# Gate-table products moved from fp32 to split fp16 one-hots, with each gate's two halves packed in one 32-bit word

A Trainium2 kernel in raw Bass, reviewed for correctness before it was run.

## The reference

~~~python
import math
import jax, jax.numpy as jnp
from jax import lax
import numpy as np
D_MODEL = 1024
BATCH = 1
SEQ = 512
DEPTH = 1
DEC_BATCH = 1
DEC_SEQ = 256
PAST_LEN = 128
GRID_W = 64
EPS = 1e-6
POOL_WIDTH = D_MODEL // 2
POOL_WINDOWS = (2, 4, 8, 16)
POOL_GROUPS = len(POOL_WINDOWS)
POOL_GROUP_DIM = POOL_WIDTH // POOL_GROUPS
HEAD_DIM = 64
N_Q_HEADS = 8
N_KV_HEADS = 2
GQA_GROUP = N_Q_HEADS // N_KV_HEADS
ATTN_WIDTH = N_Q_HEADS * HEAD_DIM
KV_WIDTH = N_KV_HEADS * HEAD_DIM
MIX_WIDTH = POOL_WIDTH + ATTN_WIDTH
IN_WIDTH = POOL_WIDTH + ATTN_WIDTH + 2 * KV_WIDTH
ROPE_HALF = HEAD_DIM // 2
ROPE_THETA = 10000.0
ATTN_SCALE = 1.0 / math.sqrt(HEAD_DIM)
Q_BLOCK = 128
PEER_HEADS = 8
PEER_NKEYS = 128
PEER_EXPERTS = PEER_NKEYS * PEER_NKEYS
PEER_KEY_DIM = 256
PEER_HALF = PEER_KEY_DIM // 2
PEER_TOPK = 16
PEER_CHUNK = 128
kernel_name = "hymba_pool_gqa_peer_encoder"
def rms_norm(x, g):
    xf = x.astype(jnp.float32)
    y = xf * lax.rsqrt(jnp.mean(xf * xf, axis=-1, keepdims=True) + EPS)
    return (y * g.astype(jnp.float32)).astype(x.dtype)
def axial_rope_angles(n):
    rows = n // GRID_W
    row = jnp.repeat(jnp.arange(rows, dtype=jnp.float32), GRID_W)
    col = jnp.tile(jnp.arange(GRID_W, dtype=jnp.float32), rows)
    inv = 1.0 / (ROPE_THETA ** (jnp.arange(0, ROPE_HALF, 2, dtype=jnp.float32) / ROPE_HALF))
    return row[:, None] * inv, col[:, None] * inv
def rotate(xh, ang):
    a, b = jnp.split(xh, 2, axis=-1)
    c = jnp.cos(ang)[None, :, None, :]
    s = jnp.sin(ang)[None, :, None, :]
    return jnp.concatenate([a * c - b * s, a * s + b * c], axis=-1)
def apply_axial_rope(x, ang_r, ang_c):
    xf = x.astype(jnp.float32)
    return jnp.concatenate([rotate(xf[..., :ROPE_HALF], ang_r),
                            rotate(xf[..., ROPE_HALF:], ang_c)], axis=-1)
def pool_mixer(xp, pool_w, pool_scale):
    b, n, _ = xp.shape
    xf = xp.astype(jnp.float32)
    cs = jnp.concatenate([jnp.zeros((b, 1, POOL_WIDTH), jnp.float32),
                          jnp.cumsum(xf, axis=1)], axis=1)
    t = jnp.arange(n)
    outs = []
    for gi, w in enumerate(POOL_WINDOWS):
        lo = jnp.clip(t - w // 2, 0, n)
        hi = jnp.clip(t + (w - w // 2), 0, n)
        sl = slice(gi * POOL_GROUP_DIM, (gi + 1) * POOL_GROUP_DIM)
        csg = cs[..., sl]
        mean = (csg[:, hi] - csg[:, lo]) / (hi - lo).astype(jnp.float32)[None, :, None]
        outs.append((mean - xf[..., sl]) @ pool_w[gi].astype(jnp.float32))
    return (jnp.concatenate(outs, axis=-1) * pool_scale.astype(jnp.float32)).astype(xp.dtype)
def gqa_attention(zq, zk, zv, q_norm_g, k_norm_g):
    b, n, _ = zq.shape
    q = zq.reshape(b, n, N_Q_HEADS, HEAD_DIM)
    k = zk.reshape(b, n, N_KV_HEADS, HEAD_DIM)
    v = zv.reshape(b, n, N_KV_HEADS, HEAD_DIM).astype(jnp.float32)
    ang_r, ang_c = axial_rope_angles(n)
    q = apply_axial_rope(rms_norm(q, q_norm_g), ang_r, ang_c) * ATTN_SCALE
    k = apply_axial_rope(rms_norm(k, k_norm_g), ang_r, ang_c)
    nb = n // Q_BLOCK
    qb = q.reshape(b, nb, Q_BLOCK, N_KV_HEADS, GQA_GROUP, HEAD_DIM).transpose(1, 0, 2, 3, 4, 5)
    def block_fn(qblk):
        s = jnp.einsum('bqkgd,bskd->bkgqs', qblk, k)
        p = jax.nn.softmax(s, axis=-1)
        return jnp.einsum('bkgqs,bskd->bqkgd', p, v)
    o = lax.map(block_fn, qb)
    return o.transpose(1, 0, 2, 3, 4, 5).reshape(b, n, ATTN_WIDTH).astype(zq.dtype)
def peer_ffn(xn, wq, subkeys, u, v):
    b, n, d = xn.shape
    xt = xn.reshape(-1, PEER_CHUNK, d)
    sk = subkeys.astype(jnp.float32)
    def chunk_fn(xc):
        q = (xc @ wq).astype(jnp.float32).reshape(PEER_CHUNK, PEER_HEADS, 2, PEER_HALF)
        s = jnp.einsum('chpe,hpke->chpk', q, sk)
        sv, si = lax.top_k(s, PEER_TOPK)
        comb = (sv[:, :, 0, :, None] + sv[:, :, 1, None, :]).reshape(PEER_CHUNK, PEER_HEADS, PEER_TOPK * PEER_TOPK)
        cv, ci = lax.top_k(comb, PEER_TOPK)
        i1 = jnp.take_along_axis(si[:, :, 0], ci // PEER_TOPK, axis=-1)
        i2 = jnp.take_along_axis(si[:, :, 1], ci % PEER_TOPK, axis=-1)
        e = i1 * PEER_NKEYS + i2
        g = jax.nn.softmax(cv, axis=-1)
        hid = jnp.einsum('cd,chkd->chk', xc, u[e], preferred_element_type=jnp.float32)
        a = jax.nn.gelu(hid, approximate=False) * g
        out = jnp.einsum('chk,chkd->cd', a, v[e].astype(jnp.float32))
        return out.astype(xc.dtype)
    return lax.map(chunk_fn, xt).reshape(b, n, d)
def encoder_layer(x, norm1_g, w_in, pool_w, pool_scale, q_norm_g, k_norm_g, w_out,
                  norm2_g, peer_wq, peer_subkeys, peer_u, peer_v):
    h = rms_norm(x, norm1_g)
    z = h @ w_in
    zp = z[..., :POOL_WIDTH]
    zq = z[..., POOL_WIDTH:POOL_WIDTH + ATTN_WIDTH]
    zk = z[..., POOL_WIDTH + ATTN_WIDTH:POOL_WIDTH + ATTN_WIDTH + KV_WIDTH]
    zv = z[..., POOL_WIDTH + ATTN_WIDTH + KV_WIDTH:]
    mix = jnp.concatenate([pool_mixer(zp, pool_w, pool_scale),
                           gqa_attention(zq, zk, zv, q_norm_g, k_norm_g)], axis=-1)
    x = x + mix @ w_out
    x = x + peer_ffn(rms_norm(x, norm2_g), peer_wq, peer_subkeys, peer_u, peer_v)
    return x
def setup_inputs(seed: int = 0) -> dict:
    key = jax.random.key(seed)
    ks = jax.random.split(key, 15)
    f32 = jnp.float32
    nrm = lambda k, shape, s: jax.random.normal(k, shape, f32) * s
    return {
        "x_prompt": nrm(ks[0], (BATCH, SEQ, D_MODEL), 1.0),
        "x_sample": nrm(ks[1], (DEC_BATCH, DEC_SEQ, D_MODEL), 1.0),
        "norm1_g": 1.0 + nrm(ks[2], (DEPTH, D_MODEL), 0.02),
        "w_in": nrm(ks[3], (DEPTH, D_MODEL, IN_WIDTH), D_MODEL ** -0.5),
        "pool_w": nrm(ks[4], (DEPTH, POOL_GROUPS, POOL_GROUP_DIM, POOL_GROUP_DIM), POOL_GROUP_DIM ** -0.5),
        "pool_scale": 1.0 + nrm(ks[5], (DEPTH, POOL_WIDTH), 0.02),
        "q_norm_g": 1.0 + nrm(ks[6], (DEPTH, HEAD_DIM), 0.02),
        "k_norm_g": 1.0 + nrm(ks[7], (DEPTH, HEAD_DIM), 0.02),
        "w_out": nrm(ks[8], (DEPTH, MIX_WIDTH, D_MODEL), MIX_WIDTH ** -0.5),
        "norm2_g": 1.0 + nrm(ks[9], (DEPTH, D_MODEL), 0.02),
        "peer_wq": nrm(ks[10], (DEPTH, D_MODEL, PEER_HEADS * PEER_KEY_DIM), D_MODEL ** -0.5),
        "peer_subkeys": nrm(ks[11], (DEPTH, PEER_HEADS, 2, PEER_NKEYS, PEER_HALF), PEER_HALF ** -0.5),
        "peer_u": nrm(ks[12], (DEPTH, PEER_EXPERTS, D_MODEL), D_MODEL ** -0.5),
        "peer_v": nrm(ks[13], (DEPTH, PEER_EXPERTS, D_MODEL), PEER_HEADS ** -0.5),
    }
def reference(x_prompt, x_sample, norm1_g, w_in, pool_w, pool_scale, q_norm_g, k_norm_g,
              w_out, norm2_g, peer_wq, peer_subkeys, peer_u, peer_v):
    y_prompt = x_prompt
    y_sample = x_sample
    for l in range(DEPTH):
        params = (norm1_g[l], w_in[l], pool_w[l], pool_scale[l], q_norm_g[l], k_norm_g[l],
                  w_out[l], norm2_g[l], peer_wq[l], peer_subkeys[l], peer_u[l], peer_v[l])
        y_prompt = encoder_layer(y_prompt, *params)
        y_sample = encoder_layer(y_sample, *params)
    return (y_prompt, y_sample)
_drawn_inputs = setup_inputs
def setup_inputs(seed=0):
    import zlib
    import numpy as np
    out = dict(_drawn_inputs(seed))
    spreads = {}
    factors = {'norm1_g': 2.779, 'pool_scale': 8.216, 'q_norm_g': 8.0, 'k_norm_g': 8.0, 'norm2_g': 21.362}
    for name, (base, spread) in spreads.items():
        noise = np.random.default_rng([zlib.crc32(name.encode()), seed]).standard_normal(out[name].shape)
        drawn = base * np.exp(spread * noise) if base else spread * noise
        out[name] = __import__('jax').numpy.asarray(drawn.astype(out[name].dtype))
    for name, factor in factors.items():
        out[name] = (out[name] * factor).astype(out[name].dtype)
    return out
~~~

## The kernel before

This version passed the check below.

Parts that the change does not touch are left out, as marked.

~~~python
import numpy as np
from contextlib import ExitStack
import concourse.bass as bass
from concourse import mybir
P = 128
D = 1024
KD = D // P
SEQ_TILES = ((0, 4), (4, 2))
TT = 6
TOK = TT * P
HALF = TOK // 2
WC = 256
N_WIN, N_WOUT, HEADS = 5, 4, 8
N_W = N_WIN + N_WOUT + HEADS
QK = 640
K_COL, V_COL, POOL_COL = 512, 640, 768
ZW = 1280
NK = 128
TOPK = 16
EPS = 1e-6
LOWEST = -3.4028234663852886e38
GRID_W, ROPE_HALF, ROPE_THETA = 64, 32, 10000.0
WINDOWS = (2, 4, 8, 16)
DT = 4
NDEN, NSPA = DT * P, (TT - DT) * P
BLK = 32
NBLK = NDEN // BLK
SG = 4
NG_DEN = NDEN // SG
REACH = max(WINDOWS) // 2
BW = P + 2 * REACH
CH = 8
RING = 6
DOTS = 2 * NK
SBUF0 = 16512
ITEMS = 2 * DOTS
PARTS = 8 * 15
def group_slab(g):
    return 8 + g * 105 // NG_DEN
def topk_slab(q):
    return 4 + q * 76 // PARTS
def dots_by(e):
    return min(5 * max(min(e - 6, 75), 0) // 3 + 11 * max(e - 81, 0) // 4, 243)
def items_by(e):
    return min(ITEMS, dots_by(NK - 1) + (ITEMS - dots_by(NK - 1)) * max(e - 1, 0) // 124)
def slab_at(i):
    return (NK - CH + i) % NK
GELU_LATE = min(e for e in range(NK) if items_by(e) >= DOTS) + 2
class Steps:
    def __init__(self, eng, sem):
        self.eng, self.sem, self.n = eng, sem, 0
    def did(self, instruction):
        instruction.then_inc(self.sem, 1)
        self.n += 1
        return self.n
    def settle(self):
        self.eng.wait_ge(self.sem, self.n)
    def step(self, instruction):
        self.did(instruction)
        self.settle()
    def rewind(self):
        self.settle()
        self.eng.sem_inc(self.sem, -self.n)
        self.n = 0
def build(nc, io):
    F32, F32R, U32 = mybir.dt.float32, mybir.dt.float32r, mybir.dt.uint32
    ALU, ACT, AX = mybir.AluOpType, mybir.ActivationFunctionType, mybir.AxisListType
    ds = bass.ds
    ctx = ExitStack()
    with ctx:
        def sb(name, words, dt=F32):
            return ctx.enter_context(nc.sbuf_tensor(name, [P, words], dt))
        def sem(name):
            return ctx.enter_context(nc.semaphore(name))
        def at(name, word, words, dt=F32):
            return nc.alloc_sbuf_tensor_at(name, [P, words], dt, offset=SBUF0 + 4 * word)
        FTh_ = at("feat_hi", 0, 6144, F32R)
        FTl_ = at("feat_lo", 6144, 6144, F32R)
        Wr_ = at("w_raw", 12288, 4096)
        Wh_ = at("w_hi", 16384, 4096, F32R)
        Wl_ = at("w_lo", 20480, 4096, F32R)
        A_ = at("arena_a", 24576, 17664)
        B_ = at("arena_b", 42240, 5760)
        KV_ = at("keys_values", 48000, 3840, F32R)
        KP_ = at("keys_padded", 24576 + 2048, 3072, F32R)
        vecs = at("vecs", 51840, 20)
        ident = at("ident", 51864, P)
        iota = at("iota", 51992, P)
        poolw = at("poolw", 52120, 4 * P)
        st = at("stats", 52632, 384)
        iu = at("index_u32", 53016, 192, U32)
        iu2 = at("topk_u32", 24576 + 9728, 512, U32)
        SP_ = at("sparse", 48000, 3840)
        eidx_ = at("expert_ids", 48000 + 2816, 256, U32)
        ring_a, ring_b, ring_c = at("ring_a", 4096, 2048), at("ring_b", 6144 + 4096, 2048), at("ring_c", 16384, 2048)
        ua_hi, ua_lo = at("ua_hi", 24576 + 13312, 1024, F32R), at("ua_lo", 24576 + 14336, 1024, F32R)
        vh_ = at("v_hi_slots", 24576 + 4096, 4096, F32R)
        vla_, vlb_ = at("v_lo_slots_a", 24576 + 8192, 2048, F32R), at("v_lo_slots_b", 24576 + 15360, 2048, F32R)
        Gb_ = at("gates_b", 0, 4096)
        yf_ = at("y_final", 6144, 4096)
        ps = ctx.enter_context(nc.psum_tensor("ps", [P, 8, 512], F32))
        def view(buf, at, *shape):
            n = int(np.prod(shape))
            v = buf[:, at:at + n]
            if len(shape) == 2:
                return v.rearrange("p (a b) -> p a b", a=shape[0])
            if len(shape) == 3:
                return v.rearrange("p (a b c) -> p a b c", a=shape[0], b=shape[1])
            if len(shape) == 4:
                return v.rearrange("p (a b c d) -> p a b c d", a=shape[0], b=shape[1], c=shape[2])
            return v
        FTh, FTl = view(FTh_, 0, KD, TOK), view(FTl_, 0, KD, TOK)
        Wr, Wh, Wl = (view(w, 0, 2, KD, WC) for w in (Wr_, Wh_, Wl_))
        g1, g2, pool_scale = vecs[:, 0:8], vecs[:, 8:16], vecs[:, 16:20]
        y = view(A_, 0, TT, D)
        z = view(A_, 6144, TT, ZW)
        qkr = view(A_, 13824, TT, QK)
        PTh, PTl = (view(w, 0, 2, 4, 2 * P) for w in (Wh_, Wl_))
        qpT = view(A_, 6144, 2, 2, TOK)
        xs = view(A_, 6144, TT, D)
        skT = view(A_, 15360, 16, P)
        xst = view(A_, 6144, KD, TOK)
        pooled = [B_[:, 0:TOK], B_[:, TOK:2 * TOK], B_[:, 0:TOK], A_[:, 1024:1024 + TOK]]
# ... lines 124 to 132 left out
        cos = view(B_, 5376, TT, 2, 16)
        sin = view(B_, 5568, TT, 2, 16)
        ss1, rs1, ss2, rs2, tmp6 = (st[:, 6 * i:6 * i + 6] for i in range(5))
        ss10, rs10, tmp10 = st[:, 32:92], st[:, 92:152], st[:, 152:212]
        nmax, rsum, rrec = st[:, 212:224], st[:, 224:236], st[:, 236:248]
        table_word, exp_word = st[:, 264:265], st[:, 265:266]
        ssum8, srec8 = st[:, 248:256], st[:, 256:264]
        def yt(t):
            return y[:, t, :] if t < DT else SP_[:, (t - DT) * D:(t - DT + 1) * D]
        FDh, FDl = view(FTh_, 0, KD, NDEN), view(FTl_, 0, KD, NDEN)
        FSh, FSl = view(FTh_, KD * NDEN, KD, NSPA), view(FTl_, KD * NDEN, KD, NSPA)
        xg = view(A_, 10240, 2, D)
        g2r = B_[:, 4736:5760]
        s_early = view(A_, 0, HEADS, 2, 256)
        s_sb = view(A_, 4096, 2, 4, 256)
        cvs = view(SP_, 2048, 2, HEADS, TOPK)
        gts = view(SP_, 2304, 2, HEADS, TOPK)
        hid = view(SP_, 2560, 2, P)
        eidx = view(eidx_, 0, 2, P)
        idxs = view(SP_, 3072, 2, 2, P)
        ring = [b[:, D * i:D * i + D] for b in (ring_a, ring_b, ring_c) for i in range(2)]
        ur = [view(w, a, KD, P) for w, a in ((A_, 12288), (Wr_, 2048), (Wr_, 3072))]
        uh = [view(w, a, KD, P) for w, a in ((ua_hi, 0), (Wh_, 2048), (Wh_, 3072))]
        ul = [view(w, a, KD, P) for w, a in ((ua_lo, 0), (Wl_, 2048), (Wl_, 3072))]
        oh_2 = view(Wr_, 0, 4, SG, P)
        oh_g = view(A_, 15360, 4, SG, P)
        Gst = view(A_, 0, 2, NK, BLK)
        s_in = view(A_, 9216, 2, 2, P)
        gel = view(B_, 0, 3, NDEN)
        s_cut = view(B_, 1536, 2, P)
        comb, comb_cut = B_[:, 1792:1928], B_[:, 1936:2072]
        sv = view(B_, 2080, 2, TOPK)
        sif = view(B_, 2112, 4, 2, TOPK)
        jf = view(B_, 2240, 2, 4, TOPK)
        CV = view(B_, 2368, HEADS, TOPK)
        IDX = view(B_, 2496, 2, P)
        CE = view(B_, 2752, HEADS, TOPK)
        par = view(B_, 4864, 2, 3, P)
        eq = view(B_, 3648, 4, TOPK, TOPK)
        G_ps = [ps[:, b, :].rearrange("p (t i) -> p i t", i=P) for b in (4, 5)]
        si_u = [view(b, 0, 4, 2, TOPK) for b in (iu, iu2)]
        ci_u = [b[:, 128:192] for b in (iu, iu2)]
        ab_u = view(iu2, 192, 2, 64)
        t_u = iu2[:, 320:384]
        vr = view(A_, 0, 4, D)
        vh = view(vh_, 0, 4, D)
        vl = [b[:, D * i:D * i + D] for b in (vla_, vlb_) for i in range(2)]
        G2 = [view(b, a, NBLK, CH, BLK) for b, a in ((B_, 1536), (Gb_, 0))]
        gel2 = view(Wr_, 0, 4, NDEN)
        gel_kept = [gel2[:, i, :] for i in range(4)] + [gel[:, i, :] for i in (1, 2, 0)] + [poolw[:, :]]
        Aw = view(A_, 12288, 2, NDEN)
        Ah, Al = view(Wl_, 0, 2, NDEN), view(Wl_, 1024, 2, NDEN)
        yf = view(yf_, 0, DT, D)
        small_in = sem("small_in")
        sq1_dve = sem("sq1_dve")
        w_first, w_first_hi, w_first_lo = sem("w_first"), sem("w_first_hi"), sem("w_first_lo")
        w_half, w_half_hi, w_half_lo = sem("w_half"), sem("w_half_hi"), sem("w_half_lo")
        xt_in = [sem(f"xt_in{i}") for i in range(KD)]
        vec_in, xr_in, sk_in = sem("vec_in"), sem("xr_in"), sem("sk_in")
        x_in = [sem(f"x_in{t}") for t in range(TT)]
        w_in = [sem(f"w_in{i}") for i in range(2)]
        band_in = [sem(f"band_in{i}") for i in range(2)]
        ft_hi, ft_lo, w_hi, w_lo = (sem(n) for n in ("ft_hi", "ft_lo", "w_hi", "w_lo"))
# ... lines 196 to 264 left out
        NG = len(units) // 2
        NU = len(units)
        def pe_split_product(out, lh, ll, rh, rl, first, last):
            nc.tensor.matmul(out, lh, rh, start=first, stop=False)
            nc.tensor.matmul(out, lh, rl, start=False, stop=False)
# ... lines 270 to 407 left out
        def _(act):
# ... lines 409 to 439 left out
            def z_out(c):
                for t in range(TT):
# ... lines 442 to 445 left out
                    nc.scalar.activation(z[:, t, c * WC:(c + 1) * WC], ps[:, (6 * c + t) % 8, 0:WC], ACT.Copy,
                                         scale=rs1[:, t:t + 1]).then_inc(z_ev, 1)
            for c in range(N_WIN):
                z_out(c)
                if c + 2 < 6:
                    w_split_hi(c + 2)
            def pooled_out(gi):
                for q, (t0, n) in enumerate(SEQ_TILES):
# ... lines 454 to 456 left out
                    nc.scalar.activation(pooled[gi][:, t0 * P:(t0 + n) * P], ps[:, q + (6 if gi == 3 else 0), 0:n * P],
                                         ACT.Copy).then_inc(pool_ev, 1)
            def mix_out(gi):
                for q, (t0, n) in enumerate(SEQ_TILES):
                    act.wait_ge(mix_mm, 2 * gi + q + 1)
                    nc.scalar.activation(FTh[:, 4 + gi, t0 * P:(t0 + n) * P], ps[:, q + (6 if gi == 3 else 2), 0:n * P],
                                         ACT.Copy, scale=pool_scale[:, gi:gi + 1]).then_inc(mix_hi, 1)
            def flip_out(r):
                act.wait_ge(qk_tr, r + 1)
                if r == 0:
                    for b, c in ((0, 512), (1, 256)):
                        for hh in range(2):
                            rows = slice(64 * hh, 64 * hh + 64)
                            nc.scalar.activation(k_padded[rows, 0, hh, b * 512:b * 512 + c], ps[rows, 6 + b, 0:c],
                                                 ACT.Copy).then_inc(k_hi, 1)
                    return
                dst, b = FTh[:, r - 1, :], 6 - 2 * (r % 2)
                nc.scalar.activation(dst[:, 0:512], ps[:, b, :], ACT.Copy).then_inc(q_hi, 1)
                nc.scalar.activation(dst[:, 512:768], ps[:, b + 1, 0:256], ACT.Copy).then_inc(q_hi, 1)
            nc.scalar.activation(exp_word, vecs[:, 0:1], ACT.Exp)
            act.wait_ge(zero_v, 2)
            nc.scalar.activation(Vh2, z[:, :, V_COL:V_COL + P].rearrange("p t (a b) -> p t a b", a=2),
                                 ACT.Copy).then_inc(v_parts, 1)
            pooled_out(0)
            flip_out(0)
# ... lines 482 to 490 left out
            def pt_out(j, u):
# ... lines 492 to 495 left out
                nc.scalar.activation(PTh[:, u // 2 % 2, 0:n, (u % 2) * P:(u % 2 + 1) * P],
                                     ps[:, 3 + u % 3, 0:n * P].rearrange("p (a b) -> p a b", a=n),
                                     ACT.Copy).then_inc(pt_hi, 1)
            def o_out(j, q):
                t0, n = SEQ_TILES[q]
                act.wait_ge(pv_mm, j * NG + (last_group[q] + 3))
                nc.scalar.activation(FTh[:, ds(j, 1), t0 * P:(t0 + n) * P].squeeze(1), ps[:, 6 + q, 0:n * P],
                                     ACT.Copy).then_inc(o_hi, 1)
            def pair(j, first=False):
                for u, (q, hh, t) in enumerate(units):
                    n = SEQ_TILES[q][1]
# ... lines 507 to 530 left out
            def flipped(i):
                k = i % 8
                act.wait_ge(xn_tr, i + 1)
                nc.scalar.activation(FSh[:, k, :] if i < 8 else FDh[:, k, :],
                                     ps[:, 4 + i % 4, 0:NSPA if i < 8 else NDEN], ACT.Copy,
                                     scale=g2[:, k:k + 1]).then_inc(xn_hi, 1)
            for i, t in enumerate(y_tiles):
                if i == 5:
# ... lines 539 to 547 left out
            for t in (0, 2):
                nc.scalar.activation(xs[:, t, :], yt(t), ACT.Copy, scale=rs2[:, t:t + 1]).then_inc(xs_act, 1)
            for i in range(8, 16):
                flipped(i)
            w_split_hi(10)
            def q_out(h, n):
                act.wait_ge(qp_mm, 4 * h + n + 1)
                dst = qpT[:, h % 2, n % 2, :]
                nc.scalar.activation(dst[:, NDEN:TOK] if n < 2 else dst[:, 0:NDEN],
                                     ps[:, n, 0:NSPA if n < 2 else NDEN], ACT.Copy).then_inc(qp_ev, 1)
            def score_out(h, i):
                t, b = score_tiles[i], 4 + (6 * h + i) % 4
# ... lines 560 to 563 left out
                nc.scalar.activation(dst, ps[:, b, 0:256], ACT.Copy,
                                     scale=rs2[:, t:t + 1] if t >= DT else 1.0).then_inc(s_ev, 1)
            def u_split_hi(e):
                act.wait_ge(u_in[e % 3], 16 * (e // 3 + 1))
                nc.scalar.activation(uh[e % 3], ur[e % 3], ACT.Copy).then_inc(u_hi, 1)
            for h in range(HEADS):
                if h >= 2:
# ... lines 571 to 577 left out
                    u_split_hi(2)
                q_out(h, 1)
                q_out(h, 2)
                if h == 0:
                    act.wait_ge(y_out, 16)
                for i in range(2):
                    score_out(h, i)
                q_out(h, 3)
                if h + 11 < N_W:
                    act.wait_ge(w_in[(h + 11) % 2], 16 * ((h + 11) // 2 + 1))
                    act.wait_ge(qp_mm, 4 * h + 4)
                    nc.scalar.activation(Wh[:, (h + 11) % 2, :, :], Wr[:, (h + 11) % 2, :, :],
                                         ACT.Copy).then_inc(w_hi, 1)
                if h == 5:
                    u_split_hi(0)
            for i in range(2, 6):
                score_out(7, i)
            def gated_one_hots(g):
                t = g // 32
                act.wait_ge(par_ev, t + 1)
                if g >= 4:
                    act.wait_ge(g_mm, g - 3)
                c = (g % 32) * SG
                for n in range(SG):
                    nc.scalar.activation(oh_g[:, g % 4, n, :], iota[:, :], ACT.Abs, scale=-1.0,
                                         bias=par[:, t % 2, 0, c + n:c + n + 1]).then_inc(oh1_ok, 1)
                act.wait_ge(oh1_ok, SG * g + SG)
                for n in range(SG):
                    ins = nc.scalar.activation(oh_g[:, g % 4, n, :], oh_g[:, g % 4, n, :], ACT.Relu, scale=-4.0,
                                               bias=par[:, t % 2, 2, c + n:c + n + 1])
                ins.then_inc(ohg_ok, 1)
            def gates_out(g):
                b = g // 8
                act.wait_ge(g_mm, g + 1)
                if g % 8 == 0 and b >= 2:
                    act.wait_ge(g_out[b % 2], 64 * (b // 2))
                nc.scalar.activation(Gst[:, b % 2, :, (g % 8) * SG:(g % 8 + 1) * SG], G_ps[g % 2],
                                     ACT.Copy).then_inc(g_ev, 1)
            def exp_of(t):
                act.wait_ge(ce_ok, softmax_tiles.index(t) + 1)
                e = gts[:, t - DT, :, :] if t >= DT else CE
                nc.scalar.activation(e, e, ACT.Exp).then_inc(ce_exp, 1)
            def v_split_hi(e):
                act.wait_ge(v_in[e % 4], 16 * (e // 4 + 1))
                nc.scalar.activation(vh[:, e % 4, :], vr[:, e % 4, :], ACT.Copy).then_inc(v_hi, 1)
            def a_split_hi(e):
                act.wait_ge(a_mul, e + 1)
                nc.scalar.activation(Ah[:, e % 2, :], Aw[:, e % 2, :], ACT.Copy).then_inc(a_hi, 1)
            def store_g(b, piece):
                c0 = 4 * piece
                act.wait_ge(g_ev, 8 * b + 8)
                act.dma_start(g_dram[c0:c0 + 4, :, b, :].rearrange("c p x -> p c x"),
                              Gst[:, b % 2, CH * c0:CH * (c0 + 4), :].rearrange("p (c e) t -> p c (e t)", c=4)
                              ).then_inc(g_out[b % 2], 16)
            for e in range(NK):
                if e == 125:
                    a_split_hi(0)
                    a_split_hi(1)
                act.wait_ge(h_mm, e + 1)
                if 3 <= e < NK - CH:
                    act.wait_ge(gel_out[e % 3], 16 * (e // 3))
                elif e == NK - CH:
# ... lines 640 to 682 left out
        def _(pool):
# ... lines 684 to 691 left out
            for t in range(0, TT, 2):
                pool.wait_ge(zn_ok, t // 2 + 1)
                ta, tb, turns = rope_views(t, rt)
                for a, c, b, s, op, dst in turns:
# ... lines 696 to 698 left out
                    if op == ALU.subtract:
                        steps.step(ins)
                ins.then_inc(rope_ok, 1)
                pool.wait_ge(rope_ok, t // 2 + 1)
            def scale(j):
                for u, (q, hh, t) in enumerate(units):
                    n = SEQ_TILES[q][1]
                    pool.wait_ge(sum_inv, j * NU + (u + 1))
                    nc.gpsimd.tensor_tensor(Pb[:, u % 4, 0:n * P], Pb[:, u % 4, 0:n * P],
                                            rrec[:, u:u + 1].to_broadcast([P, n * P]), ALU.mult).then_inc(p_ok, 1)
            with pool.Fori(0, 4) as j:
                scale(j)
# ... lines 711 to 713 left out
            for s in range(2):
                nc.gpsimd.tensor_tensor(xg[:, s, :], yt(DT + s), g2r, ALU.mult).then_inc(xg_mul, 1)
                pool.wait_ge(xg_mul, s + 1)
                nc.gpsimd.tensor_tensor(xg[:, s, :], xg[:, s, :], rs2[:, DT + s:DT + s + 1].to_broadcast([P, D]),
                                        ALU.mult).then_inc(xg_ok, 1)
            v_rows = io["v"].rearrange("a b d -> (a b) d")
            def gather(n):
# ... lines 721 to 742 left out
        def _(dve):
# ... lines 744 to 748 left out
            def w_split_lo(n):
                dve.wait_ge(w_hi, n + 1)
                tt(Wl[:, n % 2, :, :], Wr[:, n % 2, :, :], Wh[:, n % 2, :, :].bitcast(F32),
                   ALU.subtract).then_inc(w_lo, 1)
            def newton(r, root, a, tmp, ok):
                dve.wait_ge(root, 1)
# ... lines 755 to 759 left out
            dve.wait_ge(w_first_hi, 1)
            tt(Wl[:, 0, 0:2, :], Wr[:, 0, 0:2, :], Wh[:, 0, 0:2, :].bitcast(F32), ALU.subtract).then_inc(w_first_lo, 1)
            for k in range(KD):
                if k == 1:
# ... lines 764 to 771 left out
                nc.vector.scalar_tensor_tensor(FTl[:, k, :], xst[:, k, :], g1[:, k:k + 1],
                                               FTh[:, k, :].bitcast(F32), ALU.mult, ALU.subtract).then_inc(ft_lo, 1)
            w_split_lo(1)
            for t in range(3, TT):
# ... lines 776 to 865 left out
            def pair(j, first=False):
                if first:
                    row_max(j, 0)
                for u in range(NU):
# ... lines 870 to 873 left out
                    dve.wait_ge(exp_ok, j * NU + (u + 4))
                    nc.vector.reciprocal(rrec[:, u:u + 1], rsum[:, u:u + 1]).then_inc(sum_inv, 1)
                    if first and u == 2:
                        mix_rest(3)
# ... lines 878 to 894 left out
            def flipped_rest(i):
# ... lines 896 to 898 left out
                nc.vector.scalar_tensor_tensor(lo[:, k, :], ps[:, 4 + i % 4, 0:n], g2[:, k:k + 1],
                                               hi[:, k, :].bitcast(F32), ALU.mult, ALU.subtract).then_inc(xn_lo, 1)
            for c in range(N_WOUT):
                for i, t in enumerate(y_tiles):
# ... lines 903 to 909 left out
            dve.wait_ge(sq2, TT)
            ts(tmp6, ss2, 1.0 / D, EPS, ALU.mult, ALU.add).then_inc(var2, 1)
            newton(rs2, root2, tmp6, (None, ss2), None).then_inc(rstd2_ok, 1)
            for i in range(4, 8):
                flipped_rest(i)
            dve.wait_ge(rstd2_ok, 1)
            for t in (1, 3):
                ts(xs[:, t, :], yt(t), rs2[:, t:t + 1], None, ALU.mult).then_inc(xs_dve, 1)
            for i in range(8, 16):
                flipped_rest(i)
# ... lines 920 to 968 left out
            def expert_ids(t, quad):
                s, cols = t - DT, slice(64 * quad, 64 * quad + 64)
                steps.settle()
                nc.vector.scalar_tensor_tensor(eidx[:, s, cols], idxs[:, s, 0, cols], float(NK), idxs[:, s, 1, cols],
                                               ALU.mult, ALU.add).then_inc(ids_ok[s], 1)
            def u_split_lo(e):
                dve.wait_ge(u_hi, e + 1)
                tt(ul[e % 3], ur[e % 3], uh[e % 3].bitcast(F32), ALU.subtract).then_inc(u_lo, 1)
            def topk_now(t, h):
                b = t // 4
# ... lines 979 to 993 left out
            for h in range(HEADS):
# ... lines 995 to 998 left out
                if h + 11 < N_W:
                    dve.wait_ge(w_hi, h + 12)
                    tt(Wl[:, (h + 11) % 2, :, :], Wr[:, (h + 11) % 2, :, :],
                       Wh[:, (h + 11) % 2, :, :].bitcast(F32), ALU.subtract).then_inc(w_lo, 1)
                if h == 7:
                    u_split_lo(2)
                topk_now(0, h)
            steps.rewind()
            def softmax_first(t):
                src, e = (cvs[:, t - DT, :, :], gts[:, t - DT, :, :]) if t >= DT else (CV, CE)
                if 1 <= t < DT:
                    dve.wait_ge(par_tr, t)
                tt(e, src, src[:, :, 0:1].to_broadcast([P, HEADS, TOPK]), ALU.subtract).then_inc(ce_ok, 1)
            def softmax_rest(t):
                e = gts[:, t - DT, :, :] if t >= DT else CE
                dve.wait_ge(ce_exp, softmax_tiles.index(t) + 1)
                steps.step(nc.vector.tensor_reduce(ssum8, e, AX.X, ALU.add))
                steps.step(nc.vector.reciprocal(srec8, ssum8))
                tt(e, e, srec8.unsqueeze(2).to_broadcast([P, HEADS, TOPK]), ALU.mult
                   ).then_inc(gts_ok if t >= DT else gate_ok, 1)
            def one_hots(g):
                t = g // 32
                dve.wait_ge(par_ev, t + 1)
                if g >= 4:
                    dve.wait_ge(g_mm, g - 3)
                c = (g % 32) * SG
                tt(oh_2[:, g % 4, :, :], iota[:, :].unsqueeze(1).to_broadcast([P, SG, P]),
                   par[:, t % 2, 1, c:c + SG].unsqueeze(2).to_broadcast([P, SG, P]), ALU.is_equal
                   ).then_inc(oh2_ok, 1)
            def take_params(t):
                dve.wait_ge(par_tr, t + 1)
                if t >= 2:
                    dve.wait_ge(ohg_ok, 32 * (t - 1))
                nc.vector.tensor_copy(par[:, t % 2, :, :],
                                      ps[:, 6, 0:384].rearrange("p (a b) -> p a b", a=3)).then_inc(par_ev, 1)
            def part(q):
                quad, r = q // 15, q % 15
                t, h = topk_tiles[quad // 2], quad % 2 * 4 + min(r // 3, 3)
                si, ci = si_u[1][:, h % 4, :, :], ci_u[1][:, 16 * (h % 4):16 * (h % 4) + 16]
                if r == 12:
                    decode_0(1)
                elif r > 12:
                    if quad % 2 == 0 and 1 <= t < DT and r == 13:
                        dve.wait_ge(par_tr, t)
                    decode(r - 13, keys_of(t, r - 13, quad % 2))
                    if r == 14 and t >= DT:
                        expert_ids(t, quad % 2)
                elif r % 3 == 0:
                    i = score_unit(q)
                    dve.wait_ge(s_load[i % 2], 16 * (i // 2 + 1))
                    topk_0(s_in[:, i % 2, :, :], si)
                    dve.sem_inc(s_read, 1)
                elif r % 3 == 1:
                    topk_1(si, best(t, h))
                else:
                    topk_2(ci, best(t, h))
            def dot(n):
                s, j = n // P, n % P
                dve.wait_ge(row_in[n % RING], 16 * (n // RING + 1))
                nc.vector.scalar_tensor_tensor(ring[n % RING], ring[n % RING], 1.0, xg[:, s, :], ALU.mult, ALU.mult,
                                               accum_out=hid[:, s, j:j + 1]).then_inc(item_ok, 1)
            def weighted_add(n):
# ... lines 1061 to 1064 left out
                nc.vector.scalar_tensor_tensor(yt(DT + s), ring[n % RING], hid[:, s, j:j + 1], yt(DT + s),
                                               ALU.mult, ALU.add).then_inc(item_ok, 1)
            def weights_of(chunk):
                dve.wait_ge(gts_ok, 2)
# ... lines 1069 to 1072 left out
            def v_split_lo(e):
                dve.wait_ge(v_hi, e + 1)
                tt(vl[e % 4], vr[:, e % 4, :], vh[:, e % 4, :].bitcast(F32), ALU.subtract).then_inc(v_lo, 1)
            def weigh(e):
                if e < CH:
# ... lines 1078 to 1085 left out
                tt(Aw[:, e % 2, :].rearrange("p (b t) -> p b t", t=BLK),
                   src.rearrange("p (b t) -> p b t", t=BLK), G2[e // CH % 2][:, :, e % CH, :],
                   ALU.mult).then_inc(a_mul, 1)
            def a_split_lo(e):
                dve.wait_ge(a_hi, e + 1)
                tt(Al[:, e % 2, :], Aw[:, e % 2, :], Ah[:, e % 2, :].bitcast(F32), ALU.subtract).then_inc(a_lo, 1)
            softmax_first(0)
            softmax_first(4)
# ... lines 1094 to 1156 left out
        def _(pe):
# ... lines 1158 to 1164 left out
            for k in range(KD):
# ... lines 1166 to 1170 left out
                for t in range(TT):
                    last = pe_split_product(ps[:, t, 0:WC], FTh[:, k, t * P:(t + 1) * P], FTl[:, k, t * P:(t + 1) * P],
                                            Wh[:, 0, k, :], Wl[:, 0, k, :], k == 0, k == KD - 1)
                    if k == KD - 1:
                        last.then_inc(z_mm, 1)
            for c in range(1, N_WIN):
                pe.wait_ge(w_lo, c + 1)
                for t in range(TT):
                    if 6 * c + t >= 8:
                        pe.wait_ge(z_ev, 6 * c + t - 7)
                    for k in range(KD):
                        last = pe_split_product(
                            ps[:, (6 * c + t) % 8, 0:WC], FTh[:, k, t * P:(t + 1) * P], FTl[:, k, t * P:(t + 1) * P],
                            Wh[:, c % 2, k, :], Wl[:, c % 2, k, :], k == 0, k == KD - 1)
                    last.then_inc(z_mm, 1)
            def windows(gi):
                pe.wait_ge(band_in[gi % 2], 16 * (gi // 2 + 1))
# ... lines 1188 to 1207 left out
            def flip_qk(r):
# ... lines 1209 to 1213 left out
                for t in range(TT):
                    last = nc.tensor.transpose(ps[:, 6 - 2 * (r % 2) + t // 4, (t % 4) * P:(t % 4 + 1) * P],
                                               qkr[:, t, col:col + P], ident[:, :])
                last.then_inc(qk_tr, 1)
            pe.wait_ge(small_in, 16 * len(smalls))
            pe.wait_ge(z_ev, 30)
# ... lines 1220 to 1235 left out
            def scores(j, u):
# ... lines 1237 to 1240 left out
                pe_split_product(ps[:, u % 3, 0:n * P], FTh[:, j, cols], FTl[:, j, cols], k_padded[:, 0, hh, keys],
                                 k_padded[:, 1, hh, keys], True, True).then_inc(qk_mm, 1)
            def flip(j, u):
                n = SEQ_TILES[units[u][0]][1]
                pe.wait_ge(p_ok, j * NU + (u + 1))
                pe.wait_ge(pt_lo, j * NU + (u + 1))
                for s in range(n):
                    last = nc.tensor.transpose(ps[:, 3 + u % 3, s * P:(s + 1) * P],
                                               Pb[:, u % 4, s * P:(s + 1) * P], ident[:, :])
                last.then_inc(p_tr, 1)
            def values(j, g):
                q, hh, t = units[2 * g]
# ... lines 1253 to 1256 left out
                for s in range(n):
                    last = pe_split_product(ps[:, 6 + q, t * P:(t + 2) * P], Vh[:, t0 + s, feats],
                                            Vl[:, t0 + s, feats], PTh[:, g % 2, s, :], PTl[:, g % 2, s, :],
                                            hh == s == 0, hh == 1 and s == n - 1)
                last.then_inc(pv_mm, 1)
            def pair(j, first=False):
                if first:
                    for u in range(3):
# ... lines 1265 to 1293 left out
            def flip_y(i):
# ... lines 1295 to 1302 left out
                for m, t in enumerate((4, 5) if i < 8 else (0, 1, 2, 3)):
                    src = yt(t) if i < 8 else xs[:, t, :]
                    last = nc.tensor.transpose(ps[:, 4 + i % 4, m * P:(m + 1) * P], src[:, k * P:(k + 1) * P],
                                               ident[:, :])
                last.then_inc(xn_tr, 1)
            with pe.Fori(0, N_WOUT) as c:
                pe.wait_ge(w_lo, c + 6)
                for i, t in enumerate(y_tiles):
                    pe.wait_ge(y_ev, c * 6 + (i + 1))
                    for k in (4, 5, 6, 7, 0, 1, 2, 3):
                        if k == 3:
                            pe.wait_ge(o_lo, 2 + 8)
                        last = pe_split_product(
                            ps[:, t, 0:WC], FTh[:, k, t * P:(t + 1) * P], FTl[:, k, t * P:(t + 1) * P],
                            Wh[:, ds((c + 1) % 2, 1), k, :].squeeze(1), Wl[:, ds((c + 1) % 2, 1), k, :].squeeze(1),
                            k == 4, k == 3)
                    last.then_inc(y_mm, 1)
            for i in range(8):
                flip_y(i)
            pe.wait_ge(sk_in, 16)
            def key_scores(h, i):
# ... lines 1324 to 1326 left out
                for p in range(2):
                    last = mm(ps[:, 4 + n % 4, p * P:(p + 1) * P], qpT[:, h % 2, p, t * P:(t + 1) * P],
                              skT[:, 2 * h + p, :], start=True, stop=True)
                last.then_inc(s_mm, 1)
            for h in range(HEADS):
                ws = (9 + h) % 2
                pe.wait_ge(w_lo, h + 10)
                for n in range(4):
# ... lines 1335 to 1341 left out
                    if h:
                        pe.wait_ge(qp_ev, 4 * h - 3 + n)
                    fh, fl = (FSh, FSl) if n < 2 else (FDh, FDl)
                    for k in range(KD):
                        if h == 0 and n % 2 == 0:
                            pe.wait_ge(xn_lo, 4 * n + k + 1)
                        last = pe_split_product(ps[:, n, 0:NSPA if n < 2 else NDEN],
                                                Wh[:, ws, k, p * P:(p + 1) * P], Wl[:, ws, k, p * P:(p + 1) * P],
                                                fh[:, k, :], fl[:, k, :], k == 0, k == KD - 1)
                    last.then_inc(qp_mm, 1)
                    if n == 0 and h:
                        pe.wait_ge(qp_ev, 4 * h)
                        for i in range(2, 6):
                            key_scores(h - 1, i)
                    if n == 2:
                        pe.wait_ge(qp_ev, 4 * h + 2)
                        for i in range(2):
                            key_scores(h, i)
            def gate_table(g):
                pe.wait_ge(oh2_ok, g + 1)
                pe.wait_ge(ohg_ok, g + 1)
                if g >= 2:
                    pe.wait_ge(g_ev, g - 1)
                for n in range(SG):
                    last = mm(ps[:, 4 + g % 2, n * P:(n + 1) * P], oh_2[:, g % 4, n, :], oh_g[:, g % 4, n, :],
                              start=True, stop=True)
                last.then_inc(g_mm, 1)
            def flip_params(t):
                if t == 0:
                    pe.wait_ge(s_ev, 6 * HEADS)
                else:
                    pe.wait_ge(par_ev, t)
                pe.wait_ge(gate_ok, t + 1)
                for n in range(2):
                    nc.tensor.transpose(ps[:, 6, n * P:(n + 1) * P], IDX[:, n, :], ident[:, :])
                nc.tensor.transpose(ps[:, 6, 2 * P:3 * P], B_[:, 2752:2880], ident[:, :]).then_inc(par_tr, 1)
            for e in range(NK):
                pe.wait_ge(u_lo, e + 1)
                if e >= 4:
                    pe.wait_ge(gelu_ok, e - 3)
                for k in range(KD):
                    last = pe_split_product(ps[:, e % 4, :], uh[e % 3][:, k, :], ul[e % 3][:, k, :],
                                            FDh[:, k, :], FDl[:, k, :], k == 0, k == KD - 1)
                    if e == 0 and k == 1:
                        pe.wait_ge(qp_ev, 4 * HEADS)
                        for i in range(2, 6):
                            key_scores(7, i)
                    if k == 3 and groups_in(e):
                        gate_table(groups_in(e)[0])
                    if k == (7 if e == flip_slab[0] else 5):
                        for t in range(DT):
                            if flip_slab[t] == e:
                                flip_params(t)
                last.then_inc(h_mm, 1)
                for g in groups_in(e)[1:]:
                    gate_table(g)
            pe.wait_ge(g_ev, NG_DEN)
            pe.wait_ge(par_ev, DT)
            for e in range(NK):
                pe.wait_ge(a_lo, e + 1)
                pe.wait_ge(v_lo, e + 1)
                for i in range(2 * DT):
# ... lines 1404 to 1409 left out
                    if e == NK - 1:
                        last.then_inc(acc_done, 1)
                if e < NK - 1:
                    last.then_inc(a_mm, 1)
def tables():
    f = np.float32
# ... lines 1416 to 1431 left out
    return dict(ident=np.eye(P, dtype=f), iota=np.tile(np.arange(P, dtype=f), (P, 1)),
                rope=np.ascontiguousarray(rope), band=band)
def kernel(**inputs):
# ... lines 1435 to 1445 left out
    data = dict(
# ... lines 1447 to 1450 left out
        gqk=np.concatenate([np.tile(a["q_norm_g"][0], 8), np.tile(a["k_norm_g"][0], 2)]),
# ... lines 1452 to 1462 left out
    io = {k: nc.dram_tensor("in_" + k, v.shape, f32, kind="ExternalInput").ap() for k, v in data.items()}
    scratch = dict(s_dram=(HEADS, P, 4, 256), g_dram=(NK // CH, P, NBLK, CH * BLK), gel_dram=(NK, P, NDEN), y_dram=(DT, P, D))
    io.update({k: nc.dram_tensor(k, s, f32, kind="Internal").ap() for k, s in scratch.items()})
    outs = dict(y_prompt=(1, 512, D), y_sample=(1, 256, D))
    io.update({k: nc.dram_tensor(k, s, f32, kind="ExternalOutput").ap() for k, s in outs.items()})
# ... lines 1468 to 1471 left out
~~~

## The change

The gate table is built by matmuls of one-hots, which ran on fp32 operands. The change makes the plain one-hot fp16. It splits each gate, scaled by 2^15, into an fp16 high part and an fp16 remainder, stored as the two halves of one fp32 word. ScalarE still selects with Abs and Relu on whole words, using a step larger than any gate word. TensorE then reads the two halves as strided fp16 operands, accumulates both products in PSUM, and the evacuation divides by 2^15.

~~~diff
--- before.py
+++ after.py
@@ -31,8 +31,9 @@
 BW = P + 2 * REACH
 CH = 8
 RING = 6
 DOTS = 2 * NK
+GATE_UNIT, WORD_STEP = 2.0 ** 15, 2.0 ** 115
 SBUF0 = 16512
 ITEMS = 2 * DOTS
 PARTS = 8 * 15
 def group_slab(g):
@@ -62,9 +63,9 @@
         self.settle()
         self.eng.sem_inc(self.sem, -self.n)
         self.n = 0
 def build(nc, io):
-    F32, F32R, U32 = mybir.dt.float32, mybir.dt.float32r, mybir.dt.uint32
+    F32, F32R, U32, F16 = mybir.dt.float32, mybir.dt.float32r, mybir.dt.uint32, mybir.dt.float16
     ALU, ACT, AX = mybir.AluOpType, mybir.ActivationFunctionType, mybir.AxisListType
     ds = bass.ds
     ctx = ExitStack()
     with ctx:
@@ -95,8 +96,11 @@
         ring_a, ring_b, ring_c = at("ring_a", 4096, 2048), at("ring_b", 6144 + 4096, 2048), at("ring_c", 16384, 2048)
         ua_hi, ua_lo = at("ua_hi", 24576 + 13312, 1024, F32R), at("ua_lo", 24576 + 14336, 1024, F32R)
         vh_ = at("v_hi_slots", 24576 + 4096, 4096, F32R)
         vla_, vlb_ = at("v_lo_slots_a", 24576 + 8192, 2048, F32R), at("v_lo_slots_b", 24576 + 15360, 2048, F32R)
+        oh_2_ = at("one_hots", 12288, 2048, F16)
+        oh_g_, oh_w_ = at("gated", 24576 + 15360, 4096, F16), at("gated_words", 24576 + 15360, 2048)
+        par16_ = at("params_halves", 42240 + 4864, 1536, F16)
         Gb_ = at("gates_b", 0, 4096)
         yf_ = at("y_final", 6144, 4096)
         ps = ctx.enter_context(nc.psum_tensor("ps", [P, 8, 512], F32))
         def view(buf, at, *shape):
@@ -153,10 +157,10 @@
         ring = [b[:, D * i:D * i + D] for b in (ring_a, ring_b, ring_c) for i in range(2)]
         ur = [view(w, a, KD, P) for w, a in ((A_, 12288), (Wr_, 2048), (Wr_, 3072))]
         uh = [view(w, a, KD, P) for w, a in ((ua_hi, 0), (Wh_, 2048), (Wh_, 3072))]
         ul = [view(w, a, KD, P) for w, a in ((ua_lo, 0), (Wl_, 2048), (Wl_, 3072))]
-        oh_2 = view(Wr_, 0, 4, SG, P)
-        oh_g = view(A_, 15360, 4, SG, P)
+        oh_2, oh_w, oh_g = view(oh_2_, 0, 4, SG, P), view(oh_w_, 0, 4, SG, P), view(oh_g_, 0, 4, SG, 2 * P)
+        oh_lo, oh_hi = oh_g[:, :, :, 0:2 * P:2], oh_g[:, :, :, 1:2 * P:2]
         Gst = view(A_, 0, 2, NK, BLK)
         s_in = view(A_, 9216, 2, 2, P)
         gel = view(B_, 0, 3, NDEN)
         s_cut = view(B_, 1536, 2, P)
@@ -167,8 +171,10 @@
         CV = view(B_, 2368, HEADS, TOPK)
         IDX = view(B_, 2496, 2, P)
         CE = view(B_, 2752, HEADS, TOPK)
         par = view(B_, 4864, 2, 3, P)
+        gate_words = view(par16_, 0, 2, 3, 2 * P)
+        gate_lo, gate_hi = gate_words[:, :, 2, 0:2 * P:2], gate_words[:, :, 2, 1:2 * P:2]
         eq = view(B_, 3648, 4, TOPK, TOPK)
         G_ps = [ps[:, b, :].rearrange("p (t i) -> p i t", i=P) for b in (4, 5)]
         si_u = [view(b, 0, 4, 2, TOPK) for b in (iu, iu2)]
         ci_u = [b[:, 128:192] for b in (iu, iu2)]
@@ -598,22 +604,22 @@
                 if g >= 4:
                     act.wait_ge(g_mm, g - 3)
                 c = (g % 32) * SG
                 for n in range(SG):
-                    nc.scalar.activation(oh_g[:, g % 4, n, :], iota[:, :], ACT.Abs, scale=-1.0,
+                    nc.scalar.activation(oh_w[:, g % 4, n, :], iota[:, :], ACT.Abs, scale=-1.0,
                                          bias=par[:, t % 2, 0, c + n:c + n + 1]).then_inc(oh1_ok, 1)
                 act.wait_ge(oh1_ok, SG * g + SG)
                 for n in range(SG):
-                    ins = nc.scalar.activation(oh_g[:, g % 4, n, :], oh_g[:, g % 4, n, :], ACT.Relu, scale=-4.0,
+                    ins = nc.scalar.activation(oh_w[:, g % 4, n, :], oh_w[:, g % 4, n, :], ACT.Relu, scale=-WORD_STEP,
                                                bias=par[:, t % 2, 2, c + n:c + n + 1])
                 ins.then_inc(ohg_ok, 1)
             def gates_out(g):
                 b = g // 8
                 act.wait_ge(g_mm, g + 1)
                 if g % 8 == 0 and b >= 2:
                     act.wait_ge(g_out[b % 2], 64 * (b // 2))
                 nc.scalar.activation(Gst[:, b % 2, :, (g % 8) * SG:(g % 8 + 1) * SG], G_ps[g % 2],
-                                     ACT.Copy).then_inc(g_ev, 1)
+                                     ACT.Copy, scale=1.0 / GATE_UNIT).then_inc(g_ev, 1)
             def exp_of(t):
                 act.wait_ge(ce_ok, softmax_tiles.index(t) + 1)
                 e = gts[:, t - DT, :, :] if t >= DT else CE
                 nc.scalar.activation(e, e, ACT.Exp).then_inc(ce_exp, 1)
@@ -1028,10 +1034,14 @@
             def take_params(t):
                 dve.wait_ge(par_tr, t + 1)
                 if t >= 2:
                     dve.wait_ge(ohg_ok, 32 * (t - 1))
-                nc.vector.tensor_copy(par[:, t % 2, :, :],
-                                      ps[:, 6, 0:384].rearrange("p (a b) -> p a b", a=3)).then_inc(par_ev, 1)
+                steps.did(ts(gate_hi[:, t % 2, :], ps[:, 6, 256:384], GATE_UNIT, None, ALU.mult))
+                steps.did(nc.vector.tensor_copy(par[:, t % 2, 0:2, :],
+                                                ps[:, 6, 0:256].rearrange("p (a b) -> p a b", a=2)))
+                steps.settle()
+                nc.vector.scalar_tensor_tensor(gate_lo[:, t % 2, :], ps[:, 6, 256:384], GATE_UNIT, gate_hi[:, t % 2, :],
+                                               ALU.mult, ALU.subtract).then_inc(par_ev, 1)
             def part(q):
                 quad, r = q // 15, q % 15
                 t, h = topk_tiles[quad // 2], quad % 2 * 4 + min(r // 3, 3)
                 si, ci = si_u[1][:, h % 4, :, :], ci_u[1][:, 16 * (h % 4):16 * (h % 4) + 16]
@@ -1362,10 +1372,12 @@
                 pe.wait_ge(ohg_ok, g + 1)
                 if g >= 2:
                     pe.wait_ge(g_ev, g - 1)
                 for n in range(SG):
-                    last = mm(ps[:, 4 + g % 2, n * P:(n + 1) * P], oh_2[:, g % 4, n, :], oh_g[:, g % 4, n, :],
-                              start=True, stop=True)
+                    mm(ps[:, 4 + g % 2, n * P:(n + 1) * P], oh_2[:, g % 4, n, :], oh_hi[:, g % 4, n, :],
+                       start=True, stop=False)
+                    last = mm(ps[:, 4 + g % 2, n * P:(n + 1) * P], oh_2[:, g % 4, n, :], oh_lo[:, g % 4, n, :],
+                              start=False, stop=True)
                 last.then_inc(g_mm, 1)
             def flip_params(t):
                 if t == 0:
                     pe.wait_ge(s_ev, 6 * HEADS)
~~~

## The check

The check is the build for the chip, then a run in the instruction-level simulator with its race detector on. The run must end, and the outputs must be finite and agree with the reference within bounds. The ways it can end:

A. it passes
B. a data race: two accesses to the same memory (SBUF, PSUM or DRAM) that nothing orders, a PSUM bank conflict among them
C. a semaphore race: a wait that different increments can meet, or an increment or clear that is not ordered with a wait and can change what the wait sees
D. deadlock or hang: instructions wait on each other for ever, whether the build finds the cycle, the simulator stops, or the run times out
E. NaN or inf turns up in an output or on the way
F. wrong values: finite, but they differ from the reference by more than the check allows
G. a read of memory that was never written or still holds another tile's data, or an access out of bounds
H. the build refuses the kernel: no space, an operand or instruction that the hardware rules do not allow, or a check of the builder such as low-precision accumulation
I. the chip stops the program with an error

## The review, before the run

**Word packing and selection (the least trusted place).** `gate_hi` takes the odd halves and `gate_lo` the even ones, so the high part sits in the top 16 bits of the little-endian word.
- Softmax gates lie in [0, 1], so `GATE_UNIT` gives at most 32768, which is fp16 0x7800. As fp32, 0x7800xxxx has exponent field 240, so the word is below 2^114, and it is neither inf nor NaN.
- On a match, |d| is exactly 0, since `iota` and the transposed indices are exact integers. The affine is then -0 + word, and Relu returns the word bit for bit.
- On a miss, word - 2^115·|d| is negative, so the result is zero in both halves. The largest magnitude is 127·2^115, below 2^122, so nothing overflows.
- A negative remainder only sets mantissa bit 15 of the word.
- The word is an fp32 subnormal only for gates below 2^-32, so even a flush to zero is harmless.

**Precision.** High part plus remainder keep about 22 bits, with an absolute floor near 2^-40 after unscaling. No top-k decision follows the table. `scale=1.0 / GATE_UNIT` in `gates_out` undoes the factor exactly.

**`take_params` ordering.** `ts(gate_hi…)` and the `tensor_copy` both go through `steps.did`, and `steps.settle()` waits for both. Only then does `scalar_tensor_tensor` read `gate_hi`. The Trainium skill page "VectorE: DVE Perf Modes" says program order alone does not protect such a read; the wait does.
- `par_ev` is raised once, by the last instruction. Its count is still one per tile, and it implies all three writes and all three reads of bank 6 are complete. `flip_params` can therefore reuse bank 6 on `par_ev >= t`.
- Overwriting `par[:, t % 2]` still waits for `ohg_ok >= 32 * (t - 1)`, which covers every group of tile t-2. DVE's own reads of row 1 precede it in program order, and the `g_mm` waits in later `one_hots` calls cover them, since TensorE waits `oh2_ok` first.
- The subtraction has one PSUM input and one SBUF input, which is legal.

**`steps` counts.** Eight more increments over four tiles, each followed by a settle on the full count. No wait can be met by a different increment, and `rewind` uses the running `n`. The settle depends only on DVE's own work, so it adds no cycle.

**One-hot slots.** ACT and DVE still wait `g_mm >= g - 3` before rewriting a slot of four. `g_mm` is raised by the last low-half matmul, after every read of the slot. The Abs-to-Relu step in place is still ordered by `oh1_ok`.

**PSUM accumulation.** For each n, the high product uses `start=True` and the low product follows at once with `start=False`. Under the Trainium skill page "PSUM — Partial Sum Buffer", a start clears written-bits over the whole bank but not data. Starting n+1 therefore cannot harm the finished columns of n, because no group is reopened. Bank reuse still waits `g_ev >= g - 1`. The hidden products use banks 0 to 3, so they are not touched.

**Memory extents.**
- `one_hots`: 2048 fp16 values = 1024 words at 12288, inside the old 2048-word area.
- `gated`: 4096 fp16 values = 2048 words, the same bytes as `gated_words` and the old `oh_g`, ending at 17408 of arena A's 17664.
- `params_halves`: 1536 fp16 values = 768 words, exactly `par`.

No new neighbour is overlapped. Every half read was written, because `oh_w` is filled by words and both gate halves are written over 128 columns.

**Shapes and legality.** `0:2 * P:2` and `1:2 * P:2` each give 128 elements, matching the 128 PSUM columns. Both matmul operands are fp16, output is fp32, and odd halves start at 2-byte addresses, which fp16 permits in SBUF. No low-precision reduction is introduced.

**Residual doubts.** The definition of `mm` is not shown and could assume fp32. The builder might object to stepped slices or to a mixed fp32/fp16 `scalar_tensor_tensor`. The simulator's Relu must preserve the bits of very large words.

Chances: A 87%, B 2%, C 1%, D 1%, E 1%, F 4%, G 1%, H 3%, I 0%.

Forecast: A

## The result

The version read memory that it had not written, or went out of bounds.

~~~text
RuntimeError: Attempt to read data for sbuf tensor arena_b_55 (id: 12) accessed memory that's potentially conflicting with
  - params_halves_78 (line 77, 
~~~

## The repair

A later version passed the same check. Against the failing version:

~~~diff
--- before.py
+++ after.py
@@ -92,20 +92,18 @@
         iu = at("index_u32", 53016, 192, U32)
         iu2 = at("topk_u32", 24576 + 9728, 512, U32)
         SP_ = at("sparse", 48000, 3840)
         eidx_ = at("expert_ids", 48000 + 2816, 256, U32)
         ring_a, ring_b, ring_c = at("ring_a", 4096, 2048), at("ring_b", 6144 + 4096, 2048), at("ring_c", 16384, 2048)
         ua_hi, ua_lo = at("ua_hi", 24576 + 13312, 1024, F32R), at("ua_lo", 24576 + 14336, 1024, F32R)
         vh_ = at("v_hi_slots", 24576 + 4096, 4096, F32R)
         vla_, vlb_ = at("v_lo_slots_a", 24576 + 8192, 2048, F32R), at("v_lo_slots_b", 24576 + 15360, 2048, F32R)
         oh_2_ = at("one_hots", 12288, 2048, F16)
-        oh_g_, oh_w_ = at("gated", 24576 + 15360, 4096, F16), at("gated_words", 24576 + 15360, 2048)
-        par16_ = at("params_halves", 42240 + 4864, 1536, F16)
         Gb_ = at("gates_b", 0, 4096)
         yf_ = at("y_final", 6144, 4096)
         ps = ctx.enter_context(nc.psum_tensor("ps", [P, 8, 512], F32))
         def view(buf, at, *shape):
             n = int(np.prod(shape))
             v = buf[:, at:at + n]
             if len(shape) == 2:
                 return v.rearrange("p (a b) -> p a b", a=shape[0])
             if len(shape) == 3:
@@ -152,34 +150,33 @@
         cvs = view(SP_, 2048, 2, HEADS, TOPK)
         gts = view(SP_, 2304, 2, HEADS, TOPK)
         hid = view(SP_, 2560, 2, P)
         eidx = view(eidx_, 0, 2, P)
         idxs = view(SP_, 3072, 2, 2, P)
         ring = [b[:, D * i:D * i + D] for b in (ring_a, ring_b, ring_c) for i in range(2)]
         ur = [view(w, a, KD, P) for w, a in ((A_, 12288), (Wr_, 2048), (Wr_, 3072))]
         uh = [view(w, a, KD, P) for w, a in ((ua_hi, 0), (Wh_, 2048), (Wh_, 3072))]
         ul = [view(w, a, KD, P) for w, a in ((ua_lo, 0), (Wl_, 2048), (Wl_, 3072))]
-        oh_2, oh_w, oh_g = view(oh_2_, 0, 4, SG, P), view(oh_w_, 0, 4, SG, P), view(oh_g_, 0, 4, SG, 2 * P)
-        oh_lo, oh_hi = oh_g[:, :, :, 0:2 * P:2], oh_g[:, :, :, 1:2 * P:2]
+        oh_2, oh_w = view(oh_2_, 0, 4, SG, P), view(A_, 15360, 4, SG, P)
+        oh_lo, oh_hi = (view(A_[:, 15360:17408].bitcast(F16), 0, 4, SG, 2 * P)[:, :, :, i:2 * P:2] for i in range(2))
         Gst = view(A_, 0, 2, NK, BLK)
         s_in = view(A_, 9216, 2, 2, P)
         gel = view(B_, 0, 3, NDEN)
         s_cut = view(B_, 1536, 2, P)
         comb, comb_cut = B_[:, 1792:1928], B_[:, 1936:2072]
         sv = view(B_, 2080, 2, TOPK)
         sif = view(B_, 2112, 4, 2, TOPK)
         jf = view(B_, 2240, 2, 4, TOPK)
         CV = view(B_, 2368, HEADS, TOPK)
         IDX = view(B_, 2496, 2, P)
         CE = view(B_, 2752, HEADS, TOPK)
         par = view(B_, 4864, 2, 3, P)
-        gate_words = view(par16_, 0, 2, 3, 2 * P)
-        gate_lo, gate_hi = gate_words[:, :, 2, 0:2 * P:2], gate_words[:, :, 2, 1:2 * P:2]
+        gate_lo, gate_hi = (view(B_[:, 4864:5632].bitcast(F16), 0, 2, 3, 2 * P)[:, :, 2, i:2 * P:2] for i in range(2))
         eq = view(B_, 3648, 4, TOPK, TOPK)
         G_ps = [ps[:, b, :].rearrange("p (t i) -> p i t", i=P) for b in (4, 5)]
         si_u = [view(b, 0, 4, 2, TOPK) for b in (iu, iu2)]
         ci_u = [b[:, 128:192] for b in (iu, iu2)]
         ab_u = view(iu2, 192, 2, 64)
         t_u = iu2[:, 320:384]
         vr = view(A_, 0, 4, D)
         vh = view(vh_, 0, 4, D)
         vl = [b[:, D * i:D * i + D] for b in (vla_, vlb_) for i in range(2)]
~~~

## Which parts matter

Each of these was run through the same check:

- only the part of the repair at lines 161 to 162 (from `oh_2, oh_w, oh_g = view(oh_2_, 0, 4, SG, P), view(oh_w_, 0, 4, SG, P),`) of the failing version: read memory that it had not written, or went out of bounds, as before
- only the part of the repair at lines 175 to 176 (from `gate_words = view(par16_, 0, 2, 3, 2 * P)`) of the failing version: read memory that it had not written, or went out of bounds ("RuntimeError: Attempt to read data for sbuf tensor gated_76 (id: 33) accessed memory that's potentially conflicting with /   - gated_words_77 (line 77, ")
- the repair without its part at lines 101 to 102 (from `oh_g_, oh_w_ = at("gated", 24576 + 15360, 4096, F16), at("gated_words"`) of the failing version: passed the check

## Why

**The fault.** Two byte ranges are written through one tensor and read through another allocated over the same bytes. For accesses like these two, the simulator refuses a read through one SBUF tensor of bytes last written through a different one, even when every byte is valid.

**First pair: the gate parameters.** `par = view(B_, 4864, 2, 3, P)` is a view of `arena_b`, which starts at word 42240. The change adds `par16_ = at("params_halves", 42240 + 4864, 1536, F16)`. That is a separate tensor over the same 768 words.

The events run as follows.
1. `take_params` writes row 2 through `params_halves`. `gate_hi` is written by `ts`, and `gate_lo` by `scalar_tensor_tensor`.
2. The same function writes only rows 0 and 1 through `arena_b`: `par[:, t % 2, 0:2, :]`.
3. `par_ev` releases ScalarE. Its Abs takes its bias from row 0, which was written through `arena_b`.
4. Its Relu takes `bias=par[:, t % 2, 2, c + n:c + n + 1]`. This reads row 2 through `arena_b`.

Step 4 fits the message, which names a read for `arena_b_55` conflicting with `params_halves_78`. The "line 77" in the message is the allocation call inside `at`, not the reading instruction.

**Second pair: the gated one-hots.** `oh_g_, oh_w_ = at("gated", 24576 + 15360, 4096, F16), at("gated_words", 24576 + 15360, 2048)` gives two tensors one address. ScalarE writes `oh_w` through `gated_words`. TensorE reads `oh_hi` and `oh_lo` through `gated`. This lies downstream of the Relu, because `gate_table` waits for `ohg_ok`, so the first fault hides it.

**What the partial runs decide.**
- With only the one-hot lines (161 to 162) repaired, the run fails as before. The parameter pair alone is enough.
- With only the parameter lines (175 to 176) repaired, the run fails on `gated_76` against `gated_words_77`. The second pair is an independent fault of the same kind.
- With the full repair except the removal at lines 101 to 102, the check passes. The extra allocations do no harm when nothing accesses them, so their removal is tidying.

**Why the repair works.** `gate_lo` and `gate_hi` become views of `B_[:, 4864:5632].bitcast(F16)`, so writer and reader both use `arena_b`. `oh_w`, `oh_lo` and `oh_hi` all become views of `A_`, the halves through `A_[:, 15360:17408].bitcast(F16)`. The addresses, extents, dtypes of each access and semaphores stay the same. Only the tensor through which the bytes are reached changes, so the repair meets the checker's rule and does not alter the computation.

`oh_2_` stays a separate fp16 tensor over the words of `Wr_`, and the repaired version passes. `one_hots` is both written and read as `oh_2`. Sharing an address is therefore not itself the fault; crossing from one tensor to the other between write and read is.

**Not settled.** The message is cut off and names no instruction. The Relu bias as the first refused read is inferred from the code, not from printed text, and holds if the tool keeps ownership by exact bytes. Whether it does, or keeps it by a wider range, is not shown.

## On a chip

Probably only the checker objects: the written and the read views of each pair resolve to the same addresses, and the repair keeps those addresses and the same semaphores. The Trainium skill page "SBUF — State Buffer" describes an operand as a start address with steps and counts, which leaves no place for a tensor's name. No run on a chip is shown.

## The review in hindsight

The review forecast A and gave G 1%. The step that went wrong is "Every half read was written, because `oh_w` is filled by words and both gate halves are written over 128 columns." It counted bytes and assumed that a byte written through one tensor may be read through any other at that address. It did not check which tensor each write and each read goes through.

The extents paragraph came within one question of the fault. It noted that `gated` has "the same bytes as `gated_words`" and that `params_halves` is "exactly `par`", and treated both as safety.

The code showed the hazard. ScalarE writes the gated one-hots only through `oh_w` and TensorE reads them only through `oh_hi` and `oh_lo`, which belong to a different allocation. `gate_hi` and `gate_lo` belong to `par16_`, while the Relu reads `par`, a view of `B_`. Elsewhere in the printed code the kernel re-reads data under another dtype by casting a view of the same tensor, as in `Wh[:, n % 2, :, :].bitcast(F32)`. The change departed from that habit in exactly these two places.

## What to carry to other kernels

When a change reinterprets bytes under another dtype, name the tensor behind each write and each read, not only the address. A value written through one allocation and read through an overlapping one was refused in the runs above, while a `bitcast` view of the same tensor passed. Reusing an address under a new name passed where the new name was both written and read, as with `one_hots`. Look for every such pair, because here the first refusal hid a second one.
